# A change to a kernel

A Trainium2 kernel in Tile for eight cores. Each change is traced through the code before it is run; then its result is given, and at the end why.

## The inputs

From the reference program:

~~~python
D_MODEL = 1024
BATCH = 1
SEQ = 1024
DEPTH = 1
CHUNK = 64
HEAD_DIM = 64
N_HEADS_SB = 8
N_HEADS_FOX = 8
D_SB = N_HEADS_SB * HEAD_DIM
D_FOX = N_HEADS_FOX * HEAD_DIM
D_FF = 4 * D_MODEL
Q_BLOCK = 128
N_IN = 3 * D_SB + 3 * D_FOX + N_HEADS_FOX
N_MOD = 6
EPS = 1e-6
kernel_name = "hybrid_stickbreak_forgetting_adaln_block"
_drawn_inputs = setup_float32
def setup_float32(seed: int = 0) -> dict:
    key = jax.random.key(0)
    ks = jax.random.split(key, 20)
    f32 = jnp.float32
    nrm = lambda k, shape, s: (jax.random.normal(k, shape, f32) * s)
    D = D_MODEL
    return {
        "x": nrm(ks[0], (BATCH, SEQ, D), 1.0),
        "c": nrm(ks[1], (BATCH, D), 1.0),
        "w_ada": nrm(ks[2], (DEPTH, D, N_MOD * D), 0.2 * D ** -0.5),
        "b_ada": nrm(ks[3], (DEPTH, N_MOD * D), 0.02),
        "g_mix": 1.0 + nrm(ks[4], (DEPTH, D), 0.02),
        "w_in": nrm(ks[5], (DEPTH, D, N_IN), D ** -0.5),
        "b_f": 3.0 + nrm(ks[6], (DEPTH, N_HEADS_FOX), 0.5),
        "w_gate": nrm(ks[7], (DEPTH, D, 2 * D), D ** -0.5),
        "b_gate": nrm(ks[8], (DEPTH, 2 * D), 0.02),
        "w_out_sb": nrm(ks[9], (DEPTH, D_SB, D), D_SB ** -0.5),
        "w_out_fox": nrm(ks[10], (DEPTH, D_FOX, D), D_FOX ** -0.5),
        "w_o": nrm(ks[11], (DEPTH, D, D), D ** -0.5),
        "g_mlp": 1.0 + nrm(ks[12], (DEPTH, D), 0.02),
        "w_ff1": nrm(ks[13], (DEPTH, D, D_FF), D ** -0.5),
        "b_ff1": nrm(ks[14], (DEPTH, D_FF), 0.02),
        "w_ff2": nrm(ks[15], (DEPTH, D_FF, D), D_FF ** -0.5),
        "b_ff2": nrm(ks[16], (DEPTH, D), 0.02),
        "g_final": 1.0 + nrm(ks[17], (D,), 0.02),
    }
def setup_float32(seed=0):
    import zlib
    import numpy as np
    out = dict(_drawn_inputs(seed))
    spreads = {}
    factors = {'g_mix': 8.0,
     'b_f': 5.929,
     'b_gate': 21.994,
     'g_mlp': 8.0,
     'b_ff1': 8.0,
     'b_ff2': 200.0,
     'g_final': 24.266}
    for name, (base, spread) in spreads.items():
        noise = np.random.default_rng([zlib.crc32(name.encode()), seed]).standard_normal(out[name].shape)
        drawn = base * np.exp(spread * noise) if base else spread * noise
        out[name] = __import__('jax').numpy.asarray(drawn.astype(out[name].dtype))
    for name, factor in factors.items():
        out[name] = (out[name] * factor).astype(out[name].dtype)
    return out
def setup_inputs():
    return {k: jnp.asarray(v).astype(jnp.bfloat16) for k, v in setup_float32(0).items()}
~~~

## The kernel

This version passes the check below.

~~~python
import concourse.bass as bass
from concourse import mybir
from concourse.libnrt import PhysicalAddress, get_dma_mask_from_physical, logical_to_physical_core_id
ALL = ("core_a", "core_b", "hbm")
BF = mybir.dt.bfloat16
F32 = mybir.dt.float32
HF = mybir.dt.float16
ACT = mybir.ActivationFunctionType
OP = mybir.AluOpType
AX = mybir.AxisListType
NEG = -1.0e30
EPS = 1e-6
ASC = 64.0
def input_shard_spec():
    return {
        "x": (None, ALL, None),
        "c": (None, ALL),
        "w_ada": (None, ALL, None),
        "b_f": (None, ALL),
    }
def kernel(tc, ins, outs):
    from contextlib import ExitStack
    nc = tc.nc
    rg = [list(range(8))]
    pid = nc.sync.partition_id()
    V, S, G, T = nc.vector, nc.scalar, nc.gpsimd, nc.tensor
    nosync = mybir.DependencyInfo(mybir.DependencyClass.NoSync, mybir.DependencyReason.DATA)
    sync = mybir.DependencyInfo(mybir.DependencyClass.Sync, mybir.DependencyReason.DATA)
    def after(later, earlier):
        for a in later:
            for b in earlier:
                tc.add_manual_dep(a.ins, b.ins.name, nosync, reason="order")
    ctx = ExitStack()
    with ctx:
        cst = ctx.enter_context(tc.sbuf_pool(name="cst", bufs=1))
        wk = ctx.enter_context(tc.sbuf_pool(name="wk", bufs=3))
        wp = ctx.enter_context(tc.sbuf_pool(name="wp", bufs=19))
        ps = ctx.enter_context(tc.psum_pool(name="ps", bufs=8))
        def psb(dt=F32, name="pt"):
            return ps.tile([128, 512 if dt == F32 else 1024], dt, name=name, tag="ps")
        def gather(out, in_):
            with tc.collective(replica_groups=rg, shared_outs=[out], sems=1) as cc:
                inc = cc.remote_dma_broadcast_einops(out, in_, remote_sem=cc.sems[0], repeat="R p f -> S p R f")
                cc.wait_inc(cc.sems[0], inc, acquire=[out])
        xs = cst.tile([128, 1024], BF, name="xs")
        wada = cst.tile([128, 6144], BF, name="wada", tag="B12")
        cvec = cst.tile([128, 1], BF, name="cvec")
        vrA = cst.tile([56, 128], BF, name="vrA")
        vrB = cst.tile([42, 128], BF, name="vrB")
        def vrow(t, r, nm, n, eng):
            return eng.dma_start(out=t[r:r + n, :], in_=ins[nm][0].rearrange("(a p) -> a p", p=128))
        warm = cst.tile([128, 1], F32, name="warm")
        V.memset(warm[:], 0.0)
        S.activation(warm[:], warm[:], ACT.Sqrt)
        nc.sync.dma_start(out=xs[:], in_=ins["x"][0])
        nc.scalar.dma_start(out=wada[:, 1024:2048], in_=ins["w_ada"][0, :, 1024:2048])
        vrow(vrA, 8, "b_ada", 48, nc.scalar)
        vrow(vrA, 0, "g_mix", 8, nc.scalar)
        nc.scalar.dma_start(out=cvec[:], in_=ins["c"].rearrange("a p -> p a"))
        win = cst.tile([128, 8, 385], BF, name="win", tag="C6")
        wsrc = ins["w_in"][0].rearrange("(a p) n -> p a n", p=128)
        def win_load(slot, t):
            if slot == 6:
                return nc.sync.dma_start(out=win[:, :, 384:385], in_=wsrc[:, :, bass.ds(pid + 3072, 1)])
            return nc.sync.dma_start(out=win[:, :, slot * 64:slot * 64 + 64], in_=wsrc[:, :, bass.ds(pid * 64 + t * 512, 64)])
        for slot, t in ((0, 0), (1, 3), (2, 1), (3, 4)):
            win_load(slot, t)
        zer = cst.tile([128, 512], HF, name="zer")
        V.memset(zer[:], 0.0)
        def tri(name, dt, fill, pattern, cm, op, inv):
            t = cst.tile([128, 128], dt, name=name)
            V.memset(t[:], inv)
            G.affine_select(out=t[:], in_=t[:], pattern=[[pattern, 128]], compare_op=op, fill=fill, base=0, channel_multiplier=cm)
            return t
        ident = tri("ident", BF, 1.0, 1, -1, OP.not_equal, 0.0)
        identh = tri("identh", HF, 1.0, 1, -1, OP.not_equal, 0.0)
        triS = tri("triS", BF, 0.0, -1, 1, OP.is_gt, -1.0)
        triC = tri("triC", BF, 0.0, 1, -1, OP.is_ge, -1.0)
        cumF = tri("cumF", F32, 0.0, 1, -1, OP.is_ge, 1.0)
        mk_qk = tri("mk_qk", BF, NEG, -1, 1, OP.is_ge, 0.0)
        mk_kq = tri("mk_kq", BF, NEG, 1, -1, OP.is_ge, 0.0)
        bmask = cst.tile([24, 8], F32, name="bmask")
        V.memset(bmask[:], 1.0)
        G.affine_select(out=bmask[:], in_=bmask[:], pattern=[[-3, 8]], compare_op=OP.is_ge, fill=0.0, base=0, channel_multiplier=1)
        G.affine_select(out=bmask[:], in_=bmask[:], pattern=[[3, 8]], compare_op=OP.is_ge, fill=0.0, base=2, channel_multiplier=-1)
        def keep_warm(n, behind=None):
            p = psb()
            for _ in range(n):
                m = T.matmul(p[:], zer[:, 0:128], zer[:], start=True, stop=True)
                if behind:
                    after([m], [behind])
            return m
        kw = keep_warm(8)
        vp = psb(BF)
        vt = T.transpose(vp[:, 0:56], vrA[:], ident[0:56, 0:56])
        after([vt], [kw])
        vcA = cst.tile([128, 56], F32, name="vcA")
        V.tensor_scalar(vcA[:, 8:56], vp[:, 8:56], 0.125, None, OP.mult)
        V.tensor_scalar(vcA[:, 16:24], vcA[:, 16:24], 0.125, None, OP.add)
        V.tensor_copy(vcA[:, 0:8], vp[:, 0:8])
        V.tensor_scalar(vcA[:, 40:48], vcA[:, 40:48], 0.125, None, OP.add)
        gmixc = vcA[:, 0:8]
        badac = vcA[:, 8:56]
        parts = {}
        def ada_part(lo, hi, nm, behind=None):
            n = hi - lo
            p = psb()
            for t in range(lo, hi):
                m = T.matmul(p[:, t - lo:t - lo + 1], wada[:, t * 128:t * 128 + 128], cvec[:], start=True, stop=True)
                if behind:
                    after([m], [behind])
            part = cst.tile([128, n], F32, name="adp" + nm)
            parts[nm] = V.tensor_tensor(part[:], p[:, 0:n], badac[:, lo:hi], OP.add)
            return part
        def ada_sum(gat, n, nm):
            res = cst.tile([128, n], F32, name="adr" + nm)
            V.tensor_reduce(res[:], gat[:].rearrange("p r c -> p c r"), AX.X, OP.add)
            return res
        sq = wk.tile([128, 1024], F32, name="sq", tag="big", bufs=2)
        ssx = cst.tile([128, 2], F32, name="ssx")
        rx = cst.tile([128, 1], F32, name="rx")
        S.activation(sq[:, 0:512], xs[:, 0:512], ACT.Square, accum_out=ssx[:, 0:1])
        V.scalar_tensor_tensor(sq[:, 512:1024], xs[:, 512:1024], 1.0, xs[:, 512:1024], OP.mult, OP.mult, accum_out=ssx[:, 1:2])
        V.tensor_scalar(ssx[:, 1:2], ssx[:, 1:2], 1.0 / 1024, EPS, OP.mult, OP.add)
        rxs = S.activation(rx[:], ssx[:, 0:1], ACT.Sqrt, bias=ssx[:, 1:2], scale=1.0 / 1024)
        V.reciprocal(rx[:], rx[:])
        dgx = cst.tile([128, 128], HF, name="dgx")
        dgx_op = V.tensor_scalar(dgx[:], identh[:], rx[:], None, OP.mult)
        part_sc = ada_part(8, 16, "sc")
        hall = [cst.tile([128, 8, 4, 128], HF, name=f"hall{g}", tag=f"A8{g}") for g in range(2)]
        hown = [cst.tile([128, 2, 128], HF, name=f"hown{g}") for g in range(4)]
        hcp = []
        for g in range(4):
            hp = psb()
            for j in range(2):
                kk = g * 2 + j
                T.matmul(hp[:, j * 128:j * 128 + 128], xs[:, kk * 128:kk * 128 + 128], dgx[:], start=True, stop=True)
            hcp.append((S.copy if g % 2 else V.tensor_copy)(hown[g][:].rearrange("p a b -> p (a b)"), hp[:, 0:256]))
        softw = S.activation(warm[:], warm[:], ACT.Softplus)
        after([softw], hcp)
        tc.add_manual_dep(nc.sync.dma_start(out=wada[:, 0:1024], in_=ins["w_ada"][0, :, 0:1024]).ins, hcp[0].ins.name, sync, reason="gate")
        keep_warm(7)
        gsc = cst.tile([128, 8, 8], F32, name="gsc")
        gsh = cst.tile([128, 8, 8], F32, name="gsh")
        hq = [hall[g // 2][:, :, g % 2 * 2:g % 2 * 2 + 2, :] for g in range(4)]
        ctx1 = ExitStack()
        cc = ctx1.enter_context(tc.collective(replica_groups=rg, shared_outs=[gsc[:], hall[0][:], hall[1][:], gsh[:]], sems=6))
        isc = cc.remote_dma_broadcast_einops(gsc[:], part_sc[:], remote_sem=cc.sems[4], repeat="R p f -> S p R f")
        incs = [cc.remote_dma_broadcast_einops(hq[g], hown[g][:], remote_sem=cc.sems[g], repeat="R p k f -> S p R k f") for g in range(4)]
        cc.wait_inc(cc.sems[4], isc, acquire=[gsc[:]])
        A1 = cst.tile([128, 8], F32, name="A1")
        V.tensor_tensor(A1[:], ada_sum(gsc, 8, "sc")[:], gmixc, OP.mult)
        wqk = wp.tile([128, 8, 256], HF, name="wqk", tag="w")
        wv = cst.tile([128, 8, 129], HF, name="wv", tag="I4")
        for k in range(8):
            last_hv = V.tensor_scalar(wqk[:, k, :], win[:, k, 0:256], A1[:, k:k + 1], None, OP.mult)
        for a in ((4, 2), (5, 5), (6, 0)):
            tc.add_manual_dep(win_load(*a).ins, last_hv.ins.name, sync, reason="gate")
        cc.wait_inc(cc.sems[0], incs[0], acquire=[hq[0]])
        cc.wait_inc(cc.sems[1], incs[1], acquire=[hq[1]])
        def hx(k):
            return hall[k // 4][:, :, k % 4, :]
        pv = [psb() for _ in range(3)]
        pq = [psb() for _ in range(2)]
        pk = [psb() for _ in range(2)]
        def proj_qk(g, w):
            for h in range(2):
                for k in range(g * 2, g * 2 + 2):
                    m = T.matmul((pq, pk)[w][h][:], wqk[:, k, w * 128:w * 128 + 128], hx(k)[:, h * 4:h * 4 + 4, :], start=(k == 0), stop=(k == 7))
            return m
        for g in range(2):
            proj_qk(g, 0)
            mm1 = proj_qk(g, 1)
        cc.wait_inc(cc.sems[2], incs[2], acquire=[hq[2]])
        part_sh = ada_part(0, 8, "sh", mm1)
        proj_qk(2, 0)
        proj_qk(2, 1)
        ish = cc.remote_dma_broadcast_einops(gsh[:], part_sh[:], remote_sem=cc.sems[5], repeat="R p f -> S p R f")
        cc.wait_inc(cc.sems[3], incs[3], acquire=[hq[3]])
        cc.wait_inc(cc.sems[5], ish, acquire=[gsh[:]])
        ctx1.close()
        B1 = ada_sum(gsh, 8, "sh")
        B1h = cst.tile([128, 8], HF, name="B1h")
        V.tensor_copy(B1h[:], B1[:])
        gt1 = cst.tile([1, 1], HF, name="gt1")
        gate_h = parts["sh"]
        def gated(d, g):
            tc.add_manual_dep(d.ins, g.ins.name, sync, reason="gate")
            return d
        chain = []
        def load(dst, src, g=None, last=True):
            d = gated(nc.sync.dma_start(out=dst, in_=src), g or gate_h)
            if len(chain) >= 3:
                gated(d, chain[-3])
            if last:
                chain.append(d)
            return d
        def stream(shape, srcs, name, g=None):
            t = wp.tile(shape, BF, name=name, tag="w")
            pieces = srcs(t)
            for i, (dst, src) in enumerate(pieces):
                load(dst, src, g, i == len(pieces) - 1)
            return t
        def kcols(nm, k0, nk, c0, ncol, g=None):
            src = ins[nm][0].rearrange("(a p) n -> p a n", p=128)[:, k0:k0 + nk, c0:c0 + ncol]
            return stream([128, nk, ncol], lambda t: [(t[:], src)], f"{nm}_{k0}_{c0}", g)
        for r, nm, n in ((0, "g_mlp", 8), (8, "b_ff1", 32)):
            gated(vrow(vrB, r, nm, n, nc.sync), gate_h)
        gated(nc.sync.dma_start(out=vrB[40:42, :], in_=ins["b_gate"][0].rearrange("(a p) -> a p", p=128)[bass.ds(pid * 2, 2), :]), gate_h)
        bfb = cst.tile([128, 1], BF, name="bfb")
        load(bfb[:], ins["b_f"][0:1, :].to_broadcast([128, 1]))
        wg = wp.tile([128, 8, 256], BF, name="wg", tag="w")
        load(wg[:], ins["w_gate"][0].rearrange("(a p) n -> p a n", p=128)[:, :, bass.ds(pid * 256, 256)])
        load(wada[:, 2048:6144], ins["w_ada"][0, :, 2048:6144])
        wout = []
        for i in range(4):
            cs = slice(i * 256, i * 256 + 256)
            wout.append(stream([128, 8, 256], lambda t: [
                (t[0:64], ins["w_out_sb"][0].rearrange("(r d) n -> d r n", d=64)[:, :, cs]),
                (t[64:128], ins["w_out_fox"][0].rearrange("(r d) n -> d r n", d=64)[:, :, cs])], f"wout{i}"))
        wo = [kcols("w_o", 0, 8, i * 256, 256) for i in range(4)]
        b2b = cst.tile([128, 1024], BF, name="b2b")
        load(b2b[:], ins["b_ff2"][0:1, :].to_broadcast([128, 1024]))
        gfb = cst.tile([128, 1024], BF, name="gfb")
        load(gfb[:], ins["g_final"][:].unsqueeze(0).to_broadcast([128, 1024]))
        w1 = [kcols("w_ff1", 0, 8, i * 256, 256) for i in range(8)]
        ms = []
        ones = cst.tile([128, 128], BF, name="ones")
        ms.append(V.memset(ones[:], 1.0))
        onesh = cst.tile([128, 128], HF, name="onesh")
        ms.append(V.memset(onesh[:], 1.0))
        onesf = cst.tile([128, 128], F32, name="onesf")
        ms.append(V.memset(onesf[:], 1.0))
        qs = cst.tile([128, 1024], HF, name="qs", tag="E2")
        KS = cst.tile([128, 1024], HF, name="KS", tag="H2")
        qf = cst.tile([128, 1024], HF, name="qf", tag="F2")
        kf = cst.tile([128, 1024], HF, name="kf", tag="G2")
        ms.append(V.memset(qf[96:128, :], 0.0))
        ms.append(V.memset(qf[64:96, :], ASC))
        ms.append(V.memset(kf[64:96, :], 0.0))
        ms.append(V.memset(kf[96:128, :], ASC))
        vf = cst.tile([128, 8, 65], HF, name="vf")
        ms.append(V.memset(vf[:], 1.0))
        zero8 = cst.tile([128, 8], F32, name="zero8")
        ms.append(V.memset(zero8[:], 0.0))
        after(ms, [last_hv])
        vs = cst.tile([128, 8, 64], HF, name="vs")
        fraw = cst.tile([128, 8], F32, name="fraw")
        bff = cst.tile([128, 1], F32, name="bff")
        ge = cst.tile([128, 8], F32, name="ge")
        ph_sig, ph_sp, ph_exp = [], [], []
        wvo = V.tensor_tensor(wv[:, 0:4, :], win[:, 0:4, 256:385], A1[:, 0:4].unsqueeze(2).to_broadcast([128, 4, 129]), OP.mult)
        after([wvo], [parts["sh"]])
        for k in range(4, 8):
            S.activation(wv[:, k, :], win[:, k, 256:385], ACT.Copy, scale=A1[:, k:k + 1])
        proj_qk(3, 0)
        hs = [slice(h * 512, h * 512 + 512) for h in range(2)]
        proj_qk(3, 1)
        pbq = psb()
        for w in range(2):
            for k in range(8):
                T.matmul(pbq[:, w:w + 1], win[:, k, w * 128:w * 128 + 128], B1h[:, k:k + 1], start=(w == 0 and k == 0), stop=(k == 7), skip_group_check=True)
        bqk = cst.tile([128, 2], F32, name="bqk")
        V.tensor_scalar(bqk[:, 0:1], pbq[:, 0:1], 0.125, None, OP.mult)
        V.tensor_copy(bqk[:, 1:2], pbq[:, 1:2])
        bq, bk = bqk[:, 0:1], bqk[:, 1:2]
        for h in range(2):
            V.tensor_scalar(qs[:, hs[h]], pq[h][:], 0.125, bq, OP.mult, OP.add)
        for h in range(2):
            S.activation(KS[:, hs[h]], pk[h][:], ACT.Identity, bias=bk)
        for src, dst in ((qs, qf), (KS, kf)):
            V.tensor_copy(dst[0:64, :], src[64:128, :])
            V.tensor_copy(src[64:128, :], src[0:64, :])
        pbv = psb()
        for k in range(8):
            T.matmul(pbv[:, 0:129], B1h[:, k:k + 1].to_broadcast([128, 128]), win[:, k, 256:385], start=(k == 0), stop=(k == 7))
        bv = cst.tile([128, 129], F32, name="bv")
        V.tensor_copy(bv[:], pbv[:, 0:129])
        off, tot = [], 0
        for i in range(8):
            off.append(tot)
            tot += (8 - i) * 128
        beta = cst.tile([128, tot], HF, name="beta", tag="BT")
        Lt = cst.tile([128, tot], BF, name="Lt", tag="LT")
        def sb_prep(dst, func, ph):
            for pair in (((1, 0), (0, 0)), ((1, 1), (1, 2)), ((1, 3), (1, 4)), ((0, 1), (1, 5)), ((0, 2), (1, 6)), ((0, 3), (1, 7))):
                todo = []
                lone = ph is ph_sp and pair[0] in ((1, 0), (1, 1))
                for half, (h, i) in enumerate(pair):
                    q0 = max(i, 4 * h) * 128
                    q1 = (4 * h + 4) * 128
                    n = q1 - q0
                    z = psb()
                    r = slice(0, 64) if lone else slice(half * 64, half * 64 + 64)
                    T.matmul(z[:, 0:n], KS[r, i * 128:i * 128 + 128], qs[r, q0:q1], start=True, stop=True)
                    todo.append((z, n, off[i] + q0 - i * 128, i >= 4 * h))
                for z, n, o, diag in todo:
                    ph.append(S.activation(dst[:, o:o + n], z[:, 0:n], func))
                    if diag:
                        G.affine_select(out=dst[:, o:o + 128], in_=dst[:, o:o + 128], pattern=[[1, 128]], compare_op=OP.is_gt, fill=0.0, base=0, channel_multiplier=-1)
                yield
        pvv = [pv[b][:, 0:(3, 3, 2)[b] * 129].rearrange("p (j d) -> p j d", d=129) for b in range(3)]
        pvs = [slice(b * 3, min(b * 3 + 3, 8)) for b in range(3)]
        V.tensor_tensor(bff[:], bfb[:], bv[:, 128:129], OP.add)
        def v_out(b):
            n = (3, 3, 2)[b]
            for d, c in ((vs[:, pvs[b], :], 0), (vf[:, pvs[b], 0:64], 64)):
                V.tensor_tensor(d, pvv[b][:, :, c:c + 64], bv[:, c:c + 64].unsqueeze(1).to_broadcast([128, n, 64]), OP.add)
        def proj_v():
            for i in range(8):
                for k in range(8):
                    T.matmul(pv[i // 3][:, (i % 3) * 129:(i % 3) * 129 + 129], hx(k)[:, i, :], wv[:, k, :],
                             start=(k == 0 and i % 3 == 0), stop=(k == 7), skip_group_check=True)
                if i in (2, 5, 7):
                    b = i // 3
                    V.tensor_scalar(fraw[:, pvs[b]], pvv[b][:, :, 128], bff[:], -1.0, OP.add, OP.mult)
                    if i < 7:
                        v_out(b)
                yield
        pvg = proj_v()
        for _ in range(3):
            next(pvg)
        spg = sb_prep(Lt, ACT.Softplus, ph_sp)
        wgS = wp.tile([128, 8, 256], HF, name="wgS", tag="w")
        wgo = []
        next(spg)
        for r in range(4):
            next(spg)
            next(pvg)
            for k in range(r * 2, r * 2 + 2):
                wgo.append(V.tensor_scalar(wgS[:, k, :], wg[:, k, :], A1[:, k:k + 1], None, OP.mult))
        next(pvg)
        next(pvg, None)
        vpb = psb(BF)
        T.transpose(vpb[:, 0:42], vrB[:], ident[0:42, 0:42])
        vcB = cst.tile([128, 42], F32, name="vcB")
        after([V.tensor_copy(vcB[:], vpb[:, 0:42])], wgo)
        gmlpc, b1c, bgc = vcB[:, 0:8], vcB[:, 8:40], vcB[:, 40:42]
        hb = cst.tile([128, 2], F32, name="hb")
        pbg = psb()
        for j in range(2):
            for k in range(8):
                T.matmul(pbg[:, j:j + 1], wg[:, k, j * 128:j * 128 + 128], B1h[:, k:k + 1], start=(j == 0 and k == 0), stop=(k == 7), skip_group_check=True)
        V.tensor_tensor(hb[:], bgc, pbg[:, 0:2], OP.add)
        V.tensor_scalar(hb[:], hb[:], 0.5, None, OP.mult)
        ph_sp.append(S.activation(ge[:], fraw[:], ACT.Softplus))
        next(spg)
        next(spg, None)
        gi = cst.tile([128, 8], F32, name="gi")
        V.tensor_tensor_scan(gi[:], ge[:], zero8[:], 0.0, OP.add, OP.add)
        V.tensor_tensor(gi[:], gi[:], ge[:], OP.subtract)
        v_out(2)
        tg = cst.tile([128, 2, 8, 128], HF, name="tg")
        tgs = cst.tile([128, 2, 8, 128], HF, name="tgs")
        def gates():
            for j in range(2):
                for h in range(2):
                    p = psb()
                    for k in range(8):
                        T.matmul(p[:], wgS[:, k, j * 128:j * 128 + 128], hx(k)[:, h * 4:h * 4 + 4, :], start=(k == 0), stop=(k == 7))
                        if k % 2 and k < 7:
                            yield
                    yield
                    ph_exp.append(S.activation(tgs[:, j, h * 4:h * 4 + 4, :], p[:].rearrange("p (r s) -> p r s", s=128), ACT.Tanh, scale=0.5, bias=hb[:, j:j + 1]))
        btg = sb_prep(beta, ACT.Sigmoid, ph_sig)
        gg = gates()
        next(btg)
        next(btg)
        next(gg)
        p = psb()
        T.matmul(p[:, 0:8], cumF[:], ge[:], start=True, stop=False)
        T.matmul(p[:, 0:8], onesf[:], gi[:], start=False, stop=True)
        def split3(src, n, nm):
            sp = cst.tile([128, n, 3], HF, name=nm)
            ra = cst.tile([128, n], F32, name=nm + "a")
            rb = cst.tile([128, n], F32, name=nm + "b")
            V.tensor_copy(sp[:, :, 0], src)
            V.tensor_tensor(ra[:], src, sp[:, :, 0], OP.subtract)
            V.tensor_copy(sp[:, :, 1], ra[:])
            V.tensor_tensor(rb[:], ra[:], sp[:, :, 1], OP.subtract)
            V.tensor_copy(sp[:, :, 2], rb[:])
            return sp
        def split_rows(dst, sp, mask):
            n = sp.shape[1]
            p = psb()
            T.matmul(p[0:n, 0:128], sp, identh[:], start=True, stop=True)
            V.tensor_tensor(dst.rearrange("p (j s) -> p j s", s=128), p[0:n, 0:128].unsqueeze(1).to_broadcast([n, 8, 128]),
                            mask.unsqueeze(2).to_broadcast([n, 8, 128]), OP.mult)
        nF = cst.tile([128, 8], F32, name="nF")
        V.tensor_scalar(nF[:], p[:, 0:8], 1.0 / ASC, None, OP.mult)
        fsp = split3(nF[:], 8, "fsp")
        ocat = cst.tile([128, 8, 128], HF, name="ocat", tag="I2")
        nm = cst.tile([128, 8], F32, name="nm")
        nmh = cst.tile([128, 8], HF, name="nmh")
        nm2 = cst.tile([128, 8, 2], F32, name="nm2")
        V.memset(nm2[:, 0:4, 1], NEG)
        def fox_max():
            for jb in range(7, -1, -1):
                c, j = jb // 4, jb % 4
                for h in range(c + 1):
                    n = 512 if h < c else (j + 1) * 128
                    p = psb()
                    T.matmul(p[:, 0:n], qf[:, jb * 128:jb * 128 + 128], kf[:, h * 512:h * 512 + n], start=True, stop=(h < c))
                    if h == c:
                        T.matmul(p[:, j * 128:j * 128 + 128], ident[:], mk_qk[:], start=False, stop=True)
                    V.tensor_reduce(nm2[:, jb, h:h + 1], p[:, 0:n], AX.X, OP.max)
                    yield
        def fox_m():
            V.tensor_tensor(nm[:], nm2[:, :, 0], nm2[:, :, 1], OP.max)
            V.tensor_scalar(nmh[:], nm[:], -1.0 / ASC, None, OP.mult)
        def fox_s(c, i):
            q0 = max(i, 4 * c) * 128
            q1 = (4 * c + 4) * 128
            n = q1 - q0
            diag = i >= 4 * c
            p = psb()
            T.matmul(p[:, 0:n], kf[:, i * 128:i * 128 + 128], qf[:, q0:q1], start=True, stop=not diag)
            if diag:
                T.matmul(p[:, 0:128], ident[:], mk_kq[:], start=False, stop=True)
            w = wk.tile([128, 512], HF, name="pf", tag="pf", bufs=4)
            ph_exp.append(S.activation(w[:, 0:n], p[:, 0:n], ACT.Exp))
            return w
        def fox_av(c, i, O, w):
            q0 = max(i, 4 * c) * 128
            n = (4 * c + 4) * 128 - q0
            for j in range(n // 128):
                jb = q0 // 128 + j
                T.matmul(O[:, (jb - 4 * c) * 65:(jb - 4 * c) * 65 + 65], w[:, j * 128:j * 128 + 128], vf[:, i, :],
                         start=(i == 4 * c + 3), stop=(i == 0), skip_group_check=True)
        def fox_done(c, O):
            rs = cst.tile([128, 4], F32, name=f"rs{c}")
            Ov = O[:, 0:260].rearrange("p (j d) -> p j d", d=65)
            V.reciprocal(rs[:], Ov[:, :, 64])
            V.tensor_tensor(ocat[:, 4 * c:4 * c + 4, 64:128], Ov[:, :, 0:64], rs[:].unsqueeze(2).to_broadcast([128, 4, 64]), OP.mult)
        def sb_geo(c, i):
            q0 = max(i, 2 * c) * 128
            n = (2 * c + 2) * 128 - q0
            return q0 // 128, n, 256 - n, off[i] + q0 - i * 128
        def sb_p(c, i, P):
            jb, n, a, o = sb_geo(c, i)
            if i < 2 * c + 1:
                _, n1, a1, o1 = sb_geo(c, i + 1)
                T.matmul(P[:, a1:256], triC[:], Lt[:, o1:o1 + n1], start=False, stop=False, skip_group_check=True)
            T.matmul(P[:, a:256], triS[:], Lt[:, o:o + n], start=(i == 2 * c + 1), stop=False, skip_group_check=True)
            w = wk.tile([128, 256], HF, name="ws", tag="ws", bufs=8)
            ph_exp.append(S.activation(w[:, 0:n], P[:, a:256], ACT.Exp))
            V.tensor_tensor(w[:, 0:n], w[:, 0:n], beta[:, o:o + n], OP.mult)
            return w
        def sb_av(c, i, O, w):
            jb, n, a, o = sb_geo(c, i)
            for j in range(n // 128):
                T.matmul(O[:, (jb + j) * 64:(jb + j) * 64 + 64], w[:, j * 128:j * 128 + 128], vs[:, i, :],
                         start=False, stop=False, skip_group_check=True)
        def run(*gens):
            gens = list(gens)
            while gens:
                for g in list(gens):
                    if next(g, gens) is gens:
                        gens.remove(g)
        from itertools import chain as seq
        next(gg)
        next(btg)
        next(gg)
        split_rows(kf[64:88, :], fsp[:].rearrange("p j c -> p (j c)"), bmask[:])
        next(btg)
        mx = fox_max()
        for st in (mx, mx, gg, btg, mx, mx, gg, btg, mx, mx, mx, mx):
            next(st)
        Os = psb()
        T.matmul(Os[:], identh[:], zer[:], start=True, stop=False, skip_group_check=True)
        P = [psb() for _ in range(4)]
        Of = {}
        fx = [(0, i) for i in range(3, -1, -1)] + [(1, i) for i in range(7, -1, -1)]
        todo = [[(c, i) for i in range(2 * c + 1, -1, -1)] for c in range(4)]
        gatb = cst.tile([128, 8, 32], F32, name="gatb")
        orecv = cst.tile([128, 8, 128], HF, name="orecv")
        ctx2 = ExitStack()
        osend = cst.tile([128, 8, 128], HF, name="osend", tag="D2")
        def to_send(b, n):
            otp = psb(HF)
            for j in range(n):
                T.transpose(otp[:, j * 128:j * 128 + 128], ocat[:, b + j, :], identh[:])
            return V.tensor_copy(osend[:, b:b + n, :].rearrange("p a b -> p (a b)"), otp[:, 0:n * 128])
        def sb_done(b, n, eng):
            return eng(ocat[:, b:b + n, 0:64], Os[:, b * 64:(b + n) * 64].rearrange("p (j d) -> p j d", d=64))
        pend = []
        for rnd in range(9):
            new = []
            for c in (3, 2, 1, 0):
                if todo[c]:
                    i = todo[c].pop(0)[1]
                    new.append((sb_av, (c, i, Os, sb_p(c, i, P[c]))))
            if rnd < 2:
                next(mx)
                next(mx)
            if rnd == 1:
                next(mx, None)
                fox_m()
            if rnd == 2:
                split_rows(qf[96:104, :], nmh[:], ident[0:8, 0:8])
            for _ in range((0, 0, 2, 2, 3, 3, 2, 0, 0)[rnd]):
                c, i = fx.pop(0)
                if c not in Of:
                    Of[c] = psb()
                new.append((fox_av, (c, i, Of[c], fox_s(c, i))))
            for _ in range((2, 2, 1, 1, 1, 1, 1, 1, 0)[rnd]):
                next(gg, None)
            if rnd == 3:
                cc = ctx2.enter_context(tc.collective(replica_groups=rg, shared_outs=[gatb[:], tg[:, 0], orecv[:], tg[:, 1]], sems=4))
                partb = ada_part(16, 48, "b")
                inc = cc.remote_dma_broadcast_einops(gatb[:], partb[:], remote_sem=cc.sems[0], repeat="R p f -> S p R f")
                cc.wait_inc(cc.sems[0], inc, acquire=[gatb[:]])
            if rnd == 4:
                inc = cc.remote_dma_broadcast_einops(tg[:, 0], tgs[:, 0], remote_sem=cc.sems[1], rearrange="R p S f -> S p R f")
                cc.wait_inc(cc.sems[1], inc, acquire=[tg[:, 0]])
            for f, a in pend:
                f(*a)
                if f is fox_av and a[1] == 0:
                    fox_done(a[0], a[2])
            pend = new
            if rnd == 5:
                sb_done(0, 4, V.tensor_copy)
            if rnd == 6:
                sb_done(4, 2, V.tensor_copy)
            if rnd == 7:
                to_send(0, 4)
                to_send(4, 2)
        ph_exp.append(sb_done(6, 2, S.copy))
        sent = to_send(6, 2)
        mod2 = cst.tile([128, 32], F32, name="mod2")
        after([V.tensor_reduce(mod2[:], gatb[:].rearrange("p r c -> p c r"), AX.X, OP.add)], [sent])
        B2, GT2 = mod2[:, 8:16], mod2[:, 24:32]
        GT1 = cst.tile([128, 8], F32, name="GT1")
        V.tensor_scalar(GT1[:], mod2[:, 0:8], 0.5, None, OP.mult)
        A2 = cst.tile([128, 8], F32, name="A2")
        V.tensor_tensor(A2[:], mod2[:, 16:24], gmlpc, OP.mult)
        after(ph_sig, ph_sp)
        after(ph_exp, ph_sig)
        inc = cc.remote_dma_broadcast_einops(orecv[:], osend[:], remote_sem=cc.sems[2], rearrange="R p S f -> S p R f")
        cc.wait_inc(cc.sems[2], inc, acquire=[orecv[:]])
        for _ in gg:
            pass
        inc = cc.remote_dma_broadcast_einops(tg[:, 1], tgs[:, 1], remote_sem=cc.sems[3], rearrange="R p S f -> S p R f")
        cc.wait_inc(cc.sems[3], inc, acquire=[tg[:, 1]])
        ctx2.close()
        go = V.tensor_copy(gt1[:], orecv[0:1, 0, 0:1])
        w1 += [kcols("w_ff1", 0, 8, i * 256, 256, go) for i in range(8, 16)]
        w2 = [[kcols("w_ff2", f * 4, 4, h * 512, 512, go) for f in range(8)] for h in range(2)]
        sqw = S.activation(warm[:], warm[:], ACT.Sqrt)
        after([sqw], ph_exp)
        xTp = psb(BF)
        for k in range(8):
            T.transpose(xTp[:, k * 128:k * 128 + 128], xs[:, k * 128:k * 128 + 128], ident[:])
        GA = cst.tile([128, 8], F32, name="GA")
        V.tensor_tensor(GA[:], GT1[:], A2[:], OP.mult)
        xT = cst.tile([128, 8, 128], BF, name="xT")
        V.tensor_copy(xT[:].rearrange("p a b -> p (a b)"), xTp[:])
        xTA = cst.tile([128, 8, 128], HF, name="xTA")
        for n in range(8):
            V.tensor_scalar(xTA[:, n, :], xT[:, n, :], A2[:, n:n + 1], None, OP.mult)
        keep_warm(1)
        mT = cst.tile([128, 8, 128], HF, name="mT", tag="F2")
        x2T = cst.tile([128, 8, 128], HF, name="x2T", tag="C6")
        sqT = cst.tile([128, 8, 128], BF, name="sqT", tag="H2")
        x2A = cst.tile([128, 8, 129], HF, name="x2A", tag="G2")
        pw = [psb(), psb()]
        def wo_mm(k, n):
            T.matmul(pw[n // 4][:, (n % 4) * 128:(n % 4) * 128 + 128], wo[n // 2][:, k, (n % 2) * 128:(n % 2) * 128 + 128], mT[:, k, :],
                     start=(k == 0 and n % 4 == 0), stop=(k == 7), skip_group_check=True)
        for g in range(4):
            pa, pb = psb(), psb()
            for j in range(2):
                js = slice(j * 128, j * 128 + 128)
                for r in range(8):
                    T.matmul(pa[:, js], wout[g][0:64, r, js], orecv[0:64, r, :], start=(r == 0), stop=(r == 7))
                    T.matmul(pb[:, js], wout[g][64:128, r, js], orecv[64:128, r, :], start=(r == 0), stop=(r == 7))
            m1 = wk.tile([128, 256], F32, name="m1", tag="m1", bufs=2)
            m2 = wk.tile([128, 256], F32, name="m2", tag="m2", bufs=2)
            gs = slice(g * 2, g * 2 + 2)
            V.scalar_tensor_tensor(m1[:].rearrange("p (a b) -> p a b", a=2), tg[:, :, g, :], 1.0, pa[:, 0:256].rearrange("p (a b) -> p a b", a=2), OP.add, OP.mult)
            V.scalar_tensor_tensor(m2[:].rearrange("p (a b) -> p a b", a=2), tg[:, :, 4 + g, :], 1.0, pb[:, 0:256].rearrange("p (a b) -> p a b", a=2), OP.add, OP.mult)
            V.tensor_tensor(mT[:, gs, :].rearrange("p a b -> p (a b)"), m1[:], m2[:], OP.add)
        for k in range(6):
            for n in range(8):
                wo_mm(k, n)
        for n in range(8):
            wo_mm(6, n)
            wo_mm(7, n)
        for n in range(8):
            V.scalar_tensor_tensor(x2A[:, n, 0:128], pw[n // 4][:, (n % 4) * 128:(n % 4) * 128 + 128], GA[:, n:n + 1], xTA[:, n, :], OP.mult, OP.add)
        V.tensor_copy(x2A[:, :, 128], B2)
        for n in range(8):
            V.scalar_tensor_tensor(x2T[:, n, :], pw[n // 4][:, (n % 4) * 128:(n % 4) * 128 + 128], GT1[:, n:n + 1], xT[:, n, :], OP.mult, OP.add)
            if n % 4 == 3:
                S.activation(sqT[:, n - 3:n + 1, :], x2T[:, n - 3:n + 1, :], ACT.Square)
        r2 = cst.tile([128, 128], F32, name="r2")
        def rms2():
            sp2 = psb()
            for k in range(8):
                T.matmul(sp2[:, 0:128], ones[:], sqT[:, k, :], start=(k == 0), stop=(k == 7))
            epst = cst.tile([128, 1], F32, name="epst")
            G.memset(epst[:], EPS)
            S.activation(r2[:], sp2[:, 0:128], ACT.Sqrt, bias=epst[:], scale=1.0 / 1024)
            V.reciprocal(r2[:], r2[:])
        uT = cst.tile([128, 32, 128], BF, name="uT", tag="B12")
        t2 = cst.tile([128, 1024], F32, name="t2", tag="LT")
        def ff1(p, j, f, k, start):
            T.matmul(p[:, j * 129:j * 129 + 129], w1[f // 2][:, k, (f % 2) * 128:(f % 2) * 128 + 128], x2A[:, k, :], start=start, stop=(k == 7), skip_group_check=True)
        p01 = [psb(), psb()]
        for k in range(8):
            for f in range(6):
                ff1(p01[f // 3], f % 3, f, k, k == 0 and f % 3 == 0)
        rms2()
        for g in range(11):
            fs = list(range(g * 3, min(g * 3 + 3, 32)))
            nf = len(fs)
            if g < 2:
                p = p01[g]
            else:
                p = psb()
                for j, f in enumerate(fs):
                    for k in range(8):
                        ff1(p, j, f, k, k == 0 and j == 0)
            pv3 = p[:, 0:nf * 129].rearrange("p (j d) -> p j d", d=129)
            cb = wk.tile([128, 3], F32, name="cb", tag="cb")
            V.tensor_tensor(cb[:, 0:nf], pv3[:, :, 128], b1c[:, fs[0]:fs[0] + nf], OP.add)
            ur = wk.tile([128, 3, 128], F32, name="ur", tag="ur", bufs=2)
            V.tensor_tensor(ur[:, 0:nf, :], pv3[:, :, 0:128], r2[:].unsqueeze(1).to_broadcast([128, nf, 128]), OP.mult)
            uh = wk.tile([128, 3, 128], HF, name="uh", tag="uh", bufs=2)
            for j in range(nf):
                S.activation(uh[:, j, :], ur[:, j, :], ACT.Relu, bias=cb[:, j:j + 1])
            V.tensor_tensor(uT[:, fs[0]:fs[0] + nf, :], uh[:, 0:nf, :], uh[:, 0:nf, :], OP.mult)
            if g in (5, 7):
                h = (g - 5) // 2
                sl = slice(h * 512, h * 512 + 512)
                p = psb(HF)
                for k in range(4):
                    T.transpose(p[:, k * 128:k * 128 + 128], x2T[:, h * 4 + k, :], identh[:])
                V.tensor_tensor(t2[:, sl], t2[:, sl], p[:, 0:512], OP.add)
            if g == 3:
                gt2b = cst.tile([128, 1024], F32, name="gt2b")
                for h in range(2):
                    dg = wk.tile([128, 4, 128], HF, name="dg", tag="big", bufs=2)
                    for k in range(4):
                        dgo = G.tensor_scalar(dg[:, k, :], identh[:], GT2[:, h * 4 + k:h * 4 + k + 1], None, OP.mult)
                        after([dgo], [go])
                    p = psb()
                    T.matmul(p[:], onesh[:], dg[:].rearrange("p a b -> p (a b)"), start=True, stop=True)
                    V.tensor_copy(gt2b[:, h * 512:h * 512 + 512], p[:])
                t2op = G.tensor_tensor(t2[:], gt2b[:], b2b[:], OP.mult)
                after([t2op], [go])
        fall = [cst.tile([128, 8, 512], BF, name=f"fall{h}", tag=f"A8{h}") for h in range(2)]
        for h in range(2):
            after([G.memset(fall[h][:], 0.0)], [t2op])
        x3 = cst.tile([128, 1024], F32, name="x3", tag="BT")
        ss3 = cst.tile([128, 3], F32, name="ss3")
        xg = cst.tile([128, 1024], F32, name="xg", tag="I4")
        srt = cst.tile([128, 1], F32, name="srt")
        for i, (c0, c1) in enumerate(((0, 512), (512, 896), (896, 1024))):
            y = psb()
            n, h = c1 - c0, c0 // 512
            for f in range(32):
                T.matmul(y[:, 0:n], uT[:, f, :], w2[h][f // 4][:, f % 4, c0 - 512 * h:c1 - 512 * h], start=(f == 0), stop=(f == 31))
            sl = slice(c0, c1)
            V.tensor_tensor(x3[:, sl], y[:, 0:n], gt2b[:, sl], OP.mult)
            V.tensor_tensor(x3[:, sl], x3[:, sl], t2[:, sl], OP.add)
            sq3 = wk.tile([128, 512], F32, name="sq3", tag="big", bufs=2)
            S.activation(sq3[:, 0:n], x3[:, sl], ACT.Square, accum_out=ss3[:, i:i + 1])
            (G if i < 2 else V).tensor_tensor(xg[:, sl], x3[:, sl], gfb[:, sl], OP.mult)
            if i == 1:
                V.tensor_tensor(srt[:], ss3[:, 0:1], ss3[:, 1:2], OP.add)
                V.tensor_scalar(srt[:], srt[:], 1.0 / 1024, EPS, OP.mult, OP.add)
        r3 = cst.tile([128, 1], F32, name="r3")
        S.activation(r3[:], ss3[:, 2:3], ACT.Sqrt, bias=srt[:], scale=1.0 / 1024)
        V.reciprocal(r3[:], r3[:])
        fin = [cst.tile([128, 512], BF, name=f"fin{h}") for h in range(2)]
        fp = [fin[q // 2][:, q % 2 * 256:q % 2 * 256 + 256] for q in range(4)]
        for q in range(4):
            sl = slice(q * 256, q * 256 + 256)
            if q % 2:
                S.activation(fp[q], xg[:, sl], ACT.Copy, scale=r3[:])
            else:
                V.tensor_scalar(fp[q], xg[:, sl], r3[:], None, OP.mult)
        phys_of = [[logical_to_physical_core_id(lg, node, trn_type="TRN2") for lg in range(128)] for node in range(4)]
        narms = 128 if phys_of[0] == phys_of[1] else 512
        fq = [fall[q // 2][:, :, q % 2 * 256:q % 2 * 256 + 256] for q in range(4)]
        ranks = ((1, 4), (4, 8))
        parts8 = [fq[q][:, a:b, :] for q in range(4) for a, b in ranks]
        with tc.collective(replica_groups=rg, shared_outs=parts8, sems=8) as cc:
            for arm in tc.SwitchCoreId([mybir.EngineType.Pool], n=narms):
                phys = phys_of[arm.node_id_4]
                rank = arm.logical % 8
                first = arm.logical - rank
                root = phys[first]
                if rank:
                    pa = PhysicalAddress.from_phys(root, node_id=arm.node_id_4)
                    mask = get_dma_mask_from_physical(phys[arm.logical], root)
                    for q in range(4):
                        cc.remote_dma(fq[q][:, rank, :], fp[q], remote_sem=cc.sems[2 * q + rank // 4], pid=pa.pnc, routing_id=pa.rid, dma_engine_mask=mask)
                else:
                    cc.wait_entry_barrier(synchronizes=parts8)
                    def inc(r0, r1):
                        return sum(bin(get_dma_mask_from_physical(phys[first + r], root)).count("1") for r in range(r0, r1))
                    for n in range(8):
                        cc.wait_inc(cc.sems[n], inc(*ranks[n % 2]), acquire=[parts8[n]])
        ov = outs[0][0].rearrange("(r p) f -> p r f", p=128)
        for h in range(2):
            nc.scalar.dma_start(out=ov[:, 0, h * 512:h * 512 + 512], in_=fin[h][:])
        for n in range(8):
            a, b = ranks[n % 2]
            nc.sync.dma_start(out=ov[:, a:b, n // 2 * 256:n // 2 * 256 + 256], in_=parts8[n])
~~~

## The check

Each version is built for the chip and then run in the instruction-level simulator with its race detector on. The run must end, and the outputs must be finite and agree with the reference within bounds. A version can fail by a data race, a semaphore race, a deadlock, NaN or inf, wrong values, a read of memory that it has not written, or a refusal by the build. The simulator fills memory that was never written with NaN and refuses most reads of bytes that still belong to an earlier tile. Tile gives a tile its slot at its first write; tiles of one tag take their slots in the order in which the code first writes them, while other ready work may be reordered; a deadlock over slots is found when the kernel is built.

## Change 1, to the kernel above

~~~diff
--- before.py
+++ after.py
@@ -322,6 +322,7 @@
             next(pvg)
         spg = sb_prep(Lt, ACT.Softplus, ph_sp)
         wgS = wp.tile([128, 8, 256], HF, name="wgS", tag="w")
+        w1 += [kcols("w_ff1", 0, 8, i * 256, 256) for i in range(8, 10)]
         wgo = []
         next(spg)
         for r in range(4):
@@ -544,7 +545,7 @@
         cc.wait_inc(cc.sems[3], inc, acquire=[tg[:, 1]])
         ctx2.close()
         go = V.tensor_copy(gt1[:], orecv[0:1, 0, 0:1])
-        w1 += [kcols("w_ff1", 0, 8, i * 256, 256, go) for i in range(8, 16)]
+        w1 += [kcols("w_ff1", 0, 8, i * 256, 256, go) for i in range(10, 16)]
         w2 = [[kcols("w_ff2", f * 4, 4, h * 512, 512, go) for f in range(8)] for h in range(2)]
         sqw = S.activation(warm[:], warm[:], ACT.Sqrt)
         after([sqw], ph_exp)
~~~

### Trace

1. The diff in order.
 - Hunk 1: after `wgS = wp.tile(...)`, it adds two `kcols("w_ff1", 0, 8, i * 256, 256)` for i = 8, 9. It touches pool `wp`, tag "w" (bufs=19), `w1[8]`, `w1[9]`, the sync queue and `chain`.
 - Hunk 2: the later list drops from `range(8, 16)` to `range(10, 16)`. It touches the same tag and the gate `go`.

2. Indices and operands. `w1` holds 8 entries after the first list, 10 after hunk 1 and 16 after hunk 2. Entry i still holds columns i*256 to i*256+255, so `w1[f // 2]` for f = 0..31 reads the same data. Each new tile is [128, 8, 256] BF, loaded by `nc.sync.dma_start` from DRAM into SBUF, the same shape as the others. The last columns, 2304 to 2559, lie inside 4096. Nothing is out of bounds, and the values are right.

3. The gate of the new loads. With `g` = None, `load` uses `gate_h`, which is `parts["sh"]`, the add that ends `ada_part(0, 8, "sh", mm1)`; that is traced earlier. `gated(d, chain[-3])` points at loads traced earlier, those of `w1[5]` and `w1[6]`. No cycle arises from the gates themselves.

4. Slots of tag "w", by first write in code order before the change:
 - `wqk`: 1 (V.tensor_scalar over `win`).
 - `wg`: 2.
 - `wout[0..3]`: 3 to 6.
 - `wo[0..3]`: 7 to 10.
 - `w1[0..7]`: 11 to 18.
 - `wgS`: 19, first written by `V.tensor_scalar(wgS[:, k, :], wg[:, k, :], ...)` in the r = 0 trip.
 - `w1[8..15]` and the 16 `w2` tiles follow, as earlier tiles die.
 So the 19 slots exactly hold everything through `wgS` with no release needed.

5. Order after the change. Does the earlier `wgS = wp.tile(...)` reserve its slot? No: a slot is given at the first write. `kcols` calls `stream`, which issues its `dma_start` at once; the first write of `wgS` comes only after two `next(spg)` calls. The sequence is therefore 18 tiles, then `w1[8]` as 19th, `w1[9]` as 20th, `wgS` as 21st.

6. Who releases the two slots now needed?
 - `w1[8]` takes the last free slot.
 - `w1[9]` needs one release. `wqk` is read last by `proj_qk(3, 1)`, traced earlier and independent of `wgS`, so its slot comes free.
 - `wgS` needs a second release. The candidates are `wg`, `wout`, `wo` and `w1`.

7. Can `wg` free it? Its readers are the eight `V.tensor_scalar(wgS[:, k, :], wg[:, k, :], ...)` lines and the `pbg` matmuls. The first group writes `wgS` itself, so `wg` stays held until `wgS` has a slot. That is a cycle.

8. Can `wout` free it instead? Its readers are the `pa` and `pb` matmuls, which read `orecv` and write PSUM tiles of tag "ps". In code order those tiles come after the `p` of `gates()`, whose matmuls read `wgS[:, k, j * 128:...]`. Tiles of one tag are first written in code order, so `pa` cannot get a bank before the gate tile `p` has been written, which needs `wgS`. The attention tiles that feed `orecv` (the `cumF` tile, the `fox_max` tiles, `Os`, `P`) also follow the first `next(gg)`, so they sit behind the same point.

9. Can `wo` or `w1` free it? `wo` is read by `wo_mm`, which needs `mT`, itself made from `tg` and `pa`; `tg` comes from `tgs`, an output of `gates()`. `w1` is read by `ff1` with `x2A`, which follows `wo_mm`. Each of the 18 other holders (`wg`, four `wout`, four `wo`, `w1[0..8]`) and `w1[9]` waits on `wgS`.

10. Hunk 2, briefly. The remaining 6 `w1` and 16 `w2` tiles come after `go`, traced after the stuck point, so they cannot help.

11. Forecast. Data, shapes and gates are sound; the fault is the order of first writes. `wgS` becomes the 21st tile over 19 slots with only `wqk` releasable, and the next release, `wg`, needs `wgS` written. This holds on every schedule, so the build should report a deadlock over slots.

Verdict before the run: it deadlocks (chance of passing: 3 in 100).

### Result

The version deadlocked.

~~~text
concourse.bass_interp.DeadlockException: Deadlock detected!
Tile wgS_463 (needed by I-489, InstTensorScalarPtr from kernel.py::332) is waiting for a slot of tag 'w' of pool 'wp' (bufs=19); all of that tag's slots are held by w_ff1_0_0_343, w_ff1_0_1024_351, w_ff1_0_1280_353, w_ff1_0_1536_355, w_ff1_0_1792_357, w_ff1_0_2048_464, w_ff1_0_2304_466, w_ff1_0_256_345, w_ff1_0_512_347, w_ff1_0_768_349, w_o_0_0_331, w_o_0_256_333, w_o_0_512_335, w_o_0_768_337, wg_316, wout0_319, wout1_322, wout2_325, wout3_328.
If the tiles on a line above must be live at the same time, raise bufs= for their tag or give some of them another tag.
Core 0, ins I-559, InstTensorCopy from kernel.py::338 deadlocked waiting for instruction I-506, InstTensorScalarPtr from kernel.py::332 to start in instruction I-559
Core 0, ins I-559, InstTensorCopy from kernel.py::338 deadlocked waiting for instruction I-507, InstTensorScalarPtr from kernel.py::332 to start in instruction I-559
Core 0, ins I-578, InstTensorTensor from kernel.py::345 deadlocked waiting for instruction I-559, InstTensorCopy from kernel.py::338 to complete in instruction I-578
Core 0, ins I-579, InstTensorScalarPtr from kernel.py::3
~~~

## Trying a fix

Steps 5 to 9 already found this fault. `wgS_463`, first written by I-489 at line 332, waits while all 19 slots are held: `wg`, four `wout`, four `w_o` and ten `w_ff1` tiles, `w_ff1_0_2048_464` and `w_ff1_0_2304_466` included. `wgS` must be written before those two loads.

~~~diff
--- before.py
+++ after.py
@@ -323,5 +323,4 @@
         spg = sb_prep(Lt, ACT.Softplus, ph_sp)
         wgS = wp.tile([128, 8, 256], HF, name="wgS", tag="w")
-        w1 += [kcols("w_ff1", 0, 8, i * 256, 256) for i in range(8, 10)]
         wgo = []
         next(spg)
@@ -331,4 +330,5 @@
             for k in range(r * 2, r * 2 + 2):
                 wgo.append(V.tensor_scalar(wgS[:, k, :], wg[:, k, :], A1[:, k:k + 1], None, OP.mult))
+        w1 += [kcols("w_ff1", 0, 8, i * 256, 256) for i in range(8, 10)]
         next(pvg)
         next(pvg, None)
~~~

`wgS` is again the 19th tile. `w1[8]` and `w1[9]` come 20th and 21st and can take the slots of `wqk` and `wg`, whose last readers, `proj_qk(3, 1)` and the `pbg` matmuls, need neither load. The order over tag "w" equals that of the passing kernel, and no space is added. The remaining risk is the earlier gate: `gate_h` in place of `go` on the sync queue. It forms no visible cycle, so a pass is very likely. Chance of passing: 94 in 100.

The patched version passed the check.

The run confirms the repaired order of first writes; the patched version was not run on a chip. The patch cures the fault for the check, keeps hunk 2 and the two loads of hunk 1, the latter moved below the `wgS` writes, and adds no manual dependency. It gives up `w1[8]`'s free slot: `w1[8]` now waits for a released one. "`wgS` must be written before those two loads" overstates: after one load `wgS` would be 20th and could take `wqk`'s slot.

## Why change 1 failed

The rule that decides the case is that Tile gives a slot at the first write, in code order within a tag; it is in the printed check text. The unchanged kernel was protected because the loads of `w1[8..15]` stood after `go`, below the `wgS` writes, so `wgS` took the last free slot and needed no release.

On a chip. The build stops while the instructions are being ordered, so no program exists and nothing reaches a chip.

The trace in hindsight. Steps 4 to 7 decided it, and they hold: the count of first writes, and `wg` held by the instructions that write `wgS`. Steps 8 and 9 exclude `wout`, `wo` and `w1`; the message shows those tiles held, while their chains come from the code. The indices in step 3 recount correctly. The pass of the patched version agrees with step 3 that the gates form no cycle, since both loads keep `gate_h` there. The trace named no second fault, and the run showed none.

To carry over. When a load that writes its tile at once is moved up in a pool with a full tag, recount the first writes in code order, not the `tile()` calls, and check that each tile past the last slot has a holder of its own, not already taken by an earlier waiting tile, whose readers depend neither on that tile nor on a later tile of the tag.
